# A change to a kernel

A Trainium2 kernel in raw Bass. Each change is traced through the code before it is run; then its result is given, and at the end why.

## The inputs

From the reference program:

~~~python
D_MODEL = 2048
BATCH = 1
SEQ = 256
DEPTH = 2
CHUNK = 64
EPS = 1e-6
D_POOL = D_MODEL // 2
POOL_WINDOWS = (2, 4, 8, 16)
N_POOL_GROUPS = len(POOL_WINDOWS)
POOL_GROUP = D_POOL // N_POOL_GROUPS
D_CONV = D_MODEL // 2
CONV_K = 31
D_AB_IN = D_POOL + 2 * D_CONV
D_SHORT = D_MODEL
SHORT_K = 3
D_FF = 4 * D_MODEL
N_EVEN = (DEPTH + 1) // 2
N_ODD = DEPTH // 2
DEPTH_2 = 1
N_ATT_HEADS = 8
HEAD_DIM = 128
ATT_WIDTH = N_ATT_HEADS * HEAD_DIM
MOBA_BLOCK = 256
MOBA_TOPK = 3
Q_CHUNK = 128
N_SGU_GROUPS = 8
SGU_GROUP_DIM = 128
SGU_WIDTH = N_SGU_GROUPS * SGU_GROUP_DIM
SGU_CHUNK = 128
IN_SPLITS = (ATT_WIDTH, ATT_WIDTH, ATT_WIDTH, ATT_WIDTH,
             SGU_WIDTH, SGU_WIDTH, SGU_WIDTH,
             D_MODEL, D_MODEL)
IN_WIDTH = 4 * ATT_WIDTH + 3 * SGU_WIDTH + 2 * D_MODEL
NEG_INF = -1e30
_drawn_inputs = setup_inputs
def setup_inputs(seed=0):
    out = dict(first_inputs(seed))
    for name, value in second_inputs(seed + 1).items():
        if name != "x":
            out[name + "_2"] = value
    return out
def setup_inputs(seed=0):
    import zlib
    import numpy as np
    out = dict(_drawn_inputs(seed))
    spreads = {}
    factors = {'ffn_pre_g': 2.84,
     'ffn_post_g': 3.299,
     'conv_ln_g': 4.443,
     'conv_ln_b': 5.141,
     'norm_g_2': 8.0,
     'q_norm_g_2': 30.011,
     'k_norm_g_2': 30.722,
     'sgu_norm_g_2': 27.69,
     'b_spatial_2': 5.959}
    for name, (base, spread) in spreads.items():
        noise = np.random.default_rng([zlib.crc32(name.encode()), seed]).standard_normal(out[name].shape)
        drawn = base * np.exp(spread * noise) if base else spread * noise
        out[name] = __import__('jax').numpy.asarray(drawn.astype(out[name].dtype))
    for name, factor in factors.items():
        out[name] = (out[name] * factor).astype(out[name].dtype)
    return out
~~~

## The kernel

This version passes the check below. Parts that the changes do not touch are left out, as marked.

~~~python
import numpy as np
import concourse.bass as bass
from concourse import mybir
from concourse.alu_op_type import AluOpType as ALU
from collections import namedtuple
from contextlib import ExitStack
F32 = mybir.dt.float32
F32R = mybir.dt.float32r
ACT = mybir.ActivationFunctionType
AXIS = mybir.AxisListType
P = 128
TOK = 256
# ... lines 13 to 15 left out
GK = CH // P
# ... lines 17 to 19 left out
CONV_K = 31
# ... lines 21 to 26 left out
HD = 128
HPC = CH // HD
# ... lines 29 to 38 left out
TAP_SLOTS = 2
# ... lines 40 to 43 left out
STEP_K = 2
# ... lines 45 to 48 left out
for _name, _n in (("mix_pre0", 16), ("mix_pre1", 16), ("ffn_pre0", 16), ("ffn_pre1", 16), ("pre2", 16),
                  ("pool_scale", 8), ("conv_b", 8), ("ln_g", 8), ("ln_b", 8), ("b_spatial", 8),
                  ("q_g", 1), ("k_g", 1)):
# ... lines 52 to 64 stand in the diff
C_L0, C_M0, C_L1, C_M1, C_L2 = 0, 14, 62, 78, 126
N_CHUNKS = 160
def up_chunk(layer, b, j):
# ... lines 68 to 70 left out
def chunk_table(t):
# ... lines 72 to 94 left out
    for j in range(NG):
        for k, part in enumerate((1, 2, 0)):
# ... lines 97 to 100 left out
    for r, (part, j) in enumerate(((0, 0), (0, 1), (1, 0), (1, 1), (2, 0), (2, 1), (3, 0), (3, 1), (5, 0), (5, 1),
# ... lines 102 to 134 left out
EARLY_TAPS = 21
DVE_TAPS = []
for _b in (0, 2, 4, 6):
    DVE_TAPS += [(_b, _k) for _k in range(CONV_K)] + [(_b, "join")]
DVE_TAPS += [(7, _k) for _k in range(EARLY_TAPS, CONV_K)] + [(7, "join0"), (7, "join1")]
ACT_TAPS = [(_b, _k) for _b in (1, 3, 5) for _k in range(CONV_K)] + [(7, _k) for _k in range(EARLY_TAPS)]
TAP_FROM, ACT_TAP_TO, DVE_TAP_TO = 11, 55, 58
def taps_at(taps, s, end):
    if not TAP_FROM <= s < end:
        return []
    n, steps = len(taps), end - TAP_FROM
    return taps[n * (s - TAP_FROM) // steps:n * (s + 1 - TAP_FROM) // steps]
def pool_adds(taps):
    last = {1: CONV_K - 1, 3: CONV_K - 1, 5: CONV_K - 1, 7: EARLY_TAPS - 1}
    for b, k in taps:
        if k >= 2 and (k % 2 == 1 or k == last[b]):
            yield b, k // 2
        if k == last[b]:
            yield b, "join"
def pre_fills(p):
    return [("pre", p, 0, tt, h) for tt in range(NT) for h in range(2)] + \
           [("pre", p, g, h) for g in range(1, NG) for h in range(2)]
def turn_order():
    two = range(2)
# ... lines 159 to 165 stand in the diff
    yield from [("ln", tt, h) for tt in two for h in two]
    yield from [("silu", j, h) for j in two for h in two]
    for layer in two:
        yield from pre_fills(1 + 2 * layer)
        yield from [("h", layer, b, j, h) for b in range(NB) for j in two for h in two]
        if layer == 0:
            yield from pre_fills(2)
            for j in range(NG):
                yield from [("cu", j, h) for h in two] + [("bg", j, h) for h in two]
    yield from pre_fills(4)
    yield from [("qk", r, h) for r in range(4) for h in two]
    yield from [("ws", h) for h in two]
    for r in range(8, 14):
        for i in range(8):
            if (r, i) in SGU_AT:
                yield from [("sgu", (r - 11) // 2, tt) for tt in two]
            if (r, i) == (12, 5):
                yield from [("zb", 0, h) for h in two]
            for task, h in att_tasks(PE_ATT_AT, r, i):
                if task == "scores":
                    yield ("sc", h)
                elif task == "values":
                    yield ("av", h)
    yield from [("ao", 0, h) for h in two] + [("zb", 1, h) for h in two] + [("ao", 1, h) for h in two]
    yield from [("merged", g, h) for g in range(NG) for h in two]
def small_banks():
# ... lines 192 to 194 left out
    for key in turn_order():
        if key[0] == "pre" and key[1] > 0 and key[2] in BY_VECTOR:
            continue
        if key[0] not in by_vector or key[1] not in by_vector[key[0]]:
            yield key
class Signal:
    def __init__(self, sem, keys):
        self.sem, self.at, self.said = sem, {k: n + 1 for n, k in enumerate(keys)}, 0
    def of(self, *key):
        return self.at[key]
# ... lines 205 to 208 left out
def build(nc, t):
    ctx = ExitStack()
    with ctx:
        def sbuf(name, cols, dt=F32):
            return ctx.enter_context(nc.sbuf_tensor(name, [P, cols], dt))[:, :]
        def semaphore(name):
            return ctx.enter_context(nc.semaphore(name))
        def signal(name, keys):
            return Signal(semaphore(name), list(keys))
        chunks = chunk_table(t)
        n_steps = [c.nk // STEP_K for c in chunks]
        STAGE = (0, C_M0, C_L1, C_M1, C_L2, N_CHUNKS)
# ... lines 221 to 223 left out
        for first, end in zip(STAGE[:-1], STAGE[1:]):
            rest = first
            if first > 0:
                for half in range(2):
                    SEQ += [(first + n, 2 * half + i) for n in range(3) for i in range(2)]
                for half in range(2, 4):
                    SEQ += [(c, 2 * half + i) for c in (first, first + 1) for i in range(2)]
                SEQ += [(first + 2, i) for i in range(4, 8)]
                rest = first + 3
            while rest < end:
                if rest in (6, 10) or rest in FIRST_DOWN:
                    for half in range(2):
                        SEQ += [(c, 2 * half + i) for c in (rest, rest + 1) for i in range(2)]
# ... lines 237 to 245 left out
        POS = {step: s for s, step in enumerate(SEQ)}
        S0 = [POS[c, 0] for c in range(N_CHUNKS)] + [STEPS]
        S_END = [POS[c, n_steps[c] - 1] + 1 for c in range(N_CHUNKS)]
# ... lines 249 to 265 left out
        par = sbuf("par", N_PAR)
        ident = sbuf("ident", P)
# ... lines 268 to 284 left out
        rows = z_flat[0]
# ... lines 286 to 327 left out
        def par_col(name, k):
            at = (ROWS[name] if name in ROWS else name) + k
            return par[:, at:at + 1]
# ... lines 331 to 342 left out
        par_loaded, first_loaded, pool_w_loaded = (semaphore(n) for n in ("par_loaded", "first_loaded", "pool_w_loaded"))
        gain_loaded, ws_loaded, sgu_loaded, out_written = (
            semaphore(n) for n in ("gain_loaded", "ws_loaded", "sgu_loaded", "out_written"))
        tiles = range(NT)
        two = range(2)
# ... lines 348 to 367 left out
        AUX_N = {k: n for n, k in enumerate(aux)}
        CAST = [k for k in turn_order() if k[0] in ("pre", "mix", "silu", "h", "bg", "ao", "zb", "merged")]
        tile0_done = signal("tile0_done", [(c,) for c in by_token])
# ... lines 371 to 377 stand in the diff
        POOL_ADDS = list(pool_adds(ACT_TAPS))
        tap_made = signal("tap_made", [add for add in POOL_ADDS if add[1] != "join"])
        gate_made = signal("gate_made", [(q, tt) for q in range(4) for tt in tiles])
# ... lines 381 to 424 left out
        top_made = signal("top_made", [(h,) for h in range(HEADS)])
        bias_made = signal("bias_made", [(h,) for h in range(HEADS)])
        inv_made = signal("inv_made", [(h,) for h in range(HEADS)])
# ... lines 428 to 434 stand in the diff
        x_half = signal("x_half", [(p,) for p in range(4)])
        hi_second = signal("hi_second", [(p,) for p in range(1, 5)])
        gained = signal("gained", [(p, n, tt) for p in range(4) for n in range(NG) for tt in tiles])
# ... lines 438 to 447 left out
            took = act_took if evicted_by(c) == "ACT" else dve_took
            return took.sem, took.of(c, tt)
        def aux_done(key):
# ... lines 451 to 458 stand in the diff
                return conv_fed.sem, conv_fed.of(*key)
            said = {"win": pooled_made, "ln": ln_made, "silu": aff_made, "bg": y_made, "sgu": sgu_made, "sc": masked}
            if kind in said:
                return said[kind].sem, said[kind].of(*key[1:])
            return o_made.sem, o_made.of(key[1], 1)
        Z_USES = [("rows",), ("v", 0), ("v", 1), ("v", 2), ("v", 3), ("u", 0), ("p", 0), ("u", 1), ("p", 1), ("n", 0), ("n", 1)]
# ... lines 465 to 472 left out
        for n in range(NG):
            Z_USES += [("ga", n), ("gb", n)]
        Z_N = {k: n for n, k in enumerate(Z_USES)}
# ... lines 476 to 482 stand in the diff
                return c_turned.sem, c_turned.of(*rest)
            if kind == "b":
                return b_turned.sem, b_turned.of(*rest)
            if kind == "ws":
                return ws_turned.sem, ws_turned.of()
            if kind == "qk":
# ... lines 489 to 492 left out
            if kind == "h":
                return turned.sem, turned.of(*rest)
            if kind in by_pe:
                return aux_filled.sem, aux_filled.of(by_pe[kind], *rest, 1)
            if kind == "n":
                return aux_filled.sem, aux_filled.of("silu", 1, 1)
            if kind == "vb_tmp":
                return total_made.sem, total_made.of("vb", *rest)
            if kind == "gelu":
                return gelu_made.sem, gelu_made.of(*rest)
            if kind == "zb_tmp":
                return zb_gated.sem, zb_gated.of(*rest, 1)
            if kind == "ga":
# ... lines 506 to 512 left out
        def aux_bank(*key):
            n = AUX_N[key]
            return bank[4 + (n % (AUX_BANKS - 1) if n < FIRST_FILLS else (n - FIRST_FILLS) % AUX_BANKS)]
# ... lines 516 to 527 left out
        def main_bank(c, tt):
            if c in THIRD:
                return aux_bank("pre", THIRD.index(c) + 1, 0, 0, tt)
# ... lines 531 to 550 left out
        def sync_program(e):
            def load_x(g):
                e.dma_start(x[:, :, g * CH:(g + 1) * CH], x_dram[:, :, g * CH:(g + 1) * CH]).then_inc(x_loaded[g], 16)
            def load_weights(n):
                c, k = load_row[n]
                row = chunks[c].row0 + k * GK * P
# ... lines 557 to 564 left out
                src = w[row:row + GK * P, :].rearrange("(k p) c -> p k c", p=P)
                at_col = 0
                for col, width in pieces:
                    e.dma_start(dst[:, :, at_col:at_col + width], src[:, :, col:col + width]).then_inc(raw_loaded[slot], 16)
                    at_col += width
            def load_rows(n, k):
                c, i = load_row[n]
                row = chunks[c].row0 + (i * GK + k) * P
                dst = w_raw[:, n, k * CH:(k + 1) * CH].rearrange("p (j c) -> p j c", j=2)
                src = chunks[c].w[row:row + P, :].rearrange("p (j c) -> p j c", c=D_POOL)
# ... lines 575 to 580 stand in the diff
                                  ("conv_ln_g", "ln_g"), ("conv_ln_b", "ln_b"), ("q_norm_g_2", "q_g"), ("k_norm_g_2", "k_g")):
                    n = t[name].shape[1] // P
                    e.dma_start(rows[ROWS[key]:ROWS[key] + n, 0:P],
                                t[name].rearrange("l (k p) -> (l k) p", p=P)).then_inc(par_loaded, 16)
# ... lines 585 to 592 stand in the diff
            def load_gain(p):
                src = (t["mix_post_g"][0], t["ffn_post_g"][0], t["mix_post_g"][1], t["ffn_post_g"][1])[p]
                if p == 0:
                    e.wait_ge(aux_filled.sem, aux_filled.of("win", 1, 1))
# ... lines 597 to 626 left out
            for n in range(RAW_SLOTS, LOADS):
# ... lines 628 to 633 left out
                for p, c in enumerate((7, C_M0 + 1, C_L1 + 3, C_M1 + 1)):
# ... lines 635 to 661 left out
        def split_steps(e, stage, one, at):
            first, end = S0[STAGE[stage]], S_END[STAGE[stage + 1] - 1]
            for s in range(first, end - HELD):
                upto = s + AHEAD
                if stage > 0 and s < first + OPEN:
                    upto = min(upto, first + SPLIT_SLOTS - 1)
# ... lines 668 to 670 left out
                yield SEQ[s]
# ... lines 672 to 674 left out
        def split_hi_rows(e, s, k):
            part = slice(k * CH, (k + 1) * CH)
            e.wait_ge(rows_loaded[STEP_K * s + k], 16)
            e.activation(w_hi[:, s, part], raw_step(s)[:, part], ACT.Copy).then_inc(half_hi if k == 0 else hi_made, 1)
        def split_hi(e, s):
# ... lines 680 to 688 left out
            e.activation(w_hi[:, s % SPLIT_SLOTS, :], raw_step(s), ACT.Copy).then_inc(hi_made, 1)
# ... lines 690 to 707 left out
        def step_matmuls(e, c, i, which, done):
# ... lines 709 to 711 left out
            for k in range(STEP_K):
# ... lines 713 to 716 left out
                for tt in which:
                    tok = slice(tt * P, (tt + 1) * P)
                    ps = main_bank(c, tt)
                    first, last = i == 0 and k == 0, i == n - 1 and k == STEP_K - 1
# ... lines 721 to 747 left out
        def matmul_steps(e, stage):
            first, end = S0[STAGE[stage]], S_END[STAGE[stage + 1] - 1]
# ... lines 750 to 754 left out
        def pe_program(e):
            def aux_begin(*key):
                free = aux_free(*key)
                if free is not None:
                    sem, value = free
                    e.wait_ge(sem, value)
                return aux_bank(*key)
            def turn(src, *key, parts=two):
                for h in parts:
# ... lines 764 to 768 left out
                    ins.then_inc(aux_filled(*key, h), 1)
# ... lines 770 to 772 left out
            def turn_tile(p, g, tt):
                for h in two:
# ... lines 775 to 778 left out
                    b4 = aux_begin("pre", p, g, tt, h)
                    for k in two:
                        f = g * CH + (2 * h + k) * P
                        ins = e.transpose(b4[:, k * P:(k + 1) * P], x[:, tt, f:f + P], ident)
                    ins.then_inc(aux_filled("pre", p, g, tt, h), 1)
# ... lines 784 to 804 left out
            def idle_turns(n):
                for _ in range(n):
                    e.transpose(main_bank(1, 1)[:, 0:P], ident, ident)
            e.wait_ge(set_up.sem, set_up.of("ident"))
            idle_turns(12)
            e.wait_ge(first_loaded, 16)
            e.transpose(aux_begin("first")[:, 0:16], first_rows, ident[0:16, 0:16]).then_inc(aux_filled("first"), 1)
            def turn_begun(h):
                e.wait_ge(x_loaded[0] if h else x_begun, 16)
                for k in two:
                    b4 = aux_begin("pre", 0, 0, h, k)
                    for tt in tiles:
                        f = (2 * h + k) * P
                        ins = e.transpose(b4[:, tt * P:(tt + 1) * P], x[:, tt, f:f + P], ident)
                    ins.then_inc(aux_filled("pre", 0, 0, h, k), 1)
            def begun_step(s, between=None):
                hi, lo = halves["A"]
                key = ("pre", 0, s // 2, s % 2)
                for k in two:
# ... lines 824 to 827 left out
                    toks = [(main_bank(0, tt), slice(tt * P, (tt + 1) * P)) for tt in tiles]
# ... lines 829 to 849 left out
            turn_x(0, 2)
            begun_step(3)
            begun_step(4, lambda: turn_x(0, 3, (0,)))
# ... lines 853 to 864 stand in the diff
                    view = aux_begin("vg", q).rearrange("p (k t) -> p k t", k=2)
                    for k in two:
                        for tt in tiles:
                            ins = e.transpose(view[:, k, tt * P:(tt + 1) * P], z[:, z_slot("v", q), tt, k * P:(k + 1) * P], ident)
                    ins.then_inc(aux_filled("vg", q), 1)
                if (c, i) in ((5, 1), (6, 0)):
                    windows(e, aux_begin, c - 5)
                if (c, i) in ((5, 2), (6, 1)):
                    mix_pooled(e, aux_begin, c - 5)
                if (c, i) == (8, 2):
                    e.wait_ge(tap_done.sem, tap_done.of(*DVE_TAPS[-1]))
                    e.wait_ge(tap_added.sem, tap_added.of(*POOL_ADDS[-1]))
                    for tt in tiles:
                        for h in two:
                            b4 = aux_begin("ln", tt, h)
                            for b in range(4):
                                ins = e.transpose(b4[:, b * P:(b + 1) * P], conv_out[:, 4 * h + b, tt * P:(tt + 1) * P], ident)
                            ins.then_inc(aux_filled("ln", tt, h), 1)
# ... lines 883 to 890 left out
            for c, i in matmul_steps(e, 2):
                j, part = divmod(c - C_L1, 3)
# ... lines 893 to 896 left out
            for c, i in matmul_steps(e, 4):
                r = c - C_L2
                if (r, i) in SGU_AT:
# ... lines 900 to 902 left out
                    for tt in tiles:
                        b4 = aux_begin("sgu", j, tt)
                        for k in range(HPC):
                            g = HPC * j + k
                            ins = e.matmul(b4[:, k * HD:(k + 1) * HD], ws_T[:, g, :], vg[:, tt, g * HD:(g + 1) * HD],
                                           start=True, stop=True)
                        ins.then_inc(aux_filled("sgu", j, tt), 1)
# ... lines 910 to 912 left out
                for task, h in att_tasks(PE_ATT_AT, r, i):
                    pe_attention(e, aux_begin, task, h)
            held_steps(N_CHUNKS - 1, (0,))
            held_steps(N_CHUNKS - 1, (1,), step_done)
        def windows(e, aux_begin, j):
# ... lines 918 to 920 left out
            for h in two:
                g = 2 * j + h
                view = aux_begin("win", j, h).rearrange("p (k t) -> p k t", k=2)
                for k in two:
                    f = slice((2 * h + k) * P, (2 * h + k + 1) * P)
# ... lines 926 to 928 left out
                ins.then_inc(aux_filled("win", j, h), 1)
        def mix_pooled(e, aux_begin, j):
            e.wait_ge(pool_w_loaded, 16)
            pooled = z_flat[z_slot("p", j)].rearrange("p (c t) -> p c t", c=GK)
            for h in two:
                g = 2 * j + h
                view = aux_begin("mix", j, h).rearrange("p (k t) -> p k t", k=2)
# ... lines 936 to 940 left out
                ins.then_inc(aux_filled("mix", j, h), 1)
        def pe_attention(e, aux_begin, task, h):
            if task == "scores":
                ps = aux_begin("sc", h)
                e.wait_ge(qk_made.sem, qk_made.of(3, 1))
                e.matmul(ps[:, 0:TOK], q_T[:, h, P:TOK], k_T[:, h, :], start=True, stop=True)
                e.matmul(ps[:, TOK:3 * P], q_T[:, h, 0:P], k_T[:, h, 0:P], start=True,
                         stop=True).then_inc(aux_filled("sc", h), 1)
            elif task == "values":
                b4 = aux_begin("av", h)
# ... lines 951 to 955 left out
                e.matmul(b4[:, HD:2 * HD], both_probs[:, b + 1, :], v_tok[:, 1, c], start=False,
                         stop=True).then_inc(aux_filled("av", h), 1)
        def act_program(e):
# ... lines 959 to 971 left out
            def hi_scaled(buf, kt, gains, *key):
                view = aux_bank(*key).rearrange("p (k t) -> p k t", k=2)
                e.wait_ge(aux_filled.sem, aux_filled.of(*key))
                e.activation(halves[buf][0][:, kt, :], view[:, 0, :], ACT.Copy, scale=gains[0])
                e.activation(halves[buf][0][:, kt + 1, :], view[:, 1, :], ACT.Copy, scale=gains[1]).then_inc(hi_cast(*key), 1)
# ... lines 977 to 991 left out
            def hi_tile(p, g, tt):
                for h in two:
                    b4 = aux_bank("pre", p, g, tt, h)
                    e.wait_ge(aux_filled.sem, aux_filled.of("pre", p, g, tt, h))
                    for k in two:
                        kt = GK * g + 2 * h + k
                        ins = e.activation(halves["A"][0][:, kt, tt * P:(tt + 1) * P], b4[:, k * P:(k + 1) * P],
                                           ACT.Copy, scale=par_col(PRE_COL[p], kt))
                    ins.then_inc(hi_cast("pre", p, g, tt, h), 1)
            def hi_begun(h, k):
                kt = 2 * h + k
                e.wait_ge(aux_filled.sem, aux_filled.of("pre", 0, 0, h, k))
                e.activation(halves["A"][0][:, kt, :], aux_bank("pre", 0, 0, h, k)[:, 0:TOK], ACT.Copy,
                             scale=par_col(FIRST_COL, kt)).then_inc(hi_cast("pre", 0, 0, h, k), 1)
            def hi_plain(buf, group, *key):
                for h in two:
                    view = aux_bank(*key, h).rearrange("p (k t) -> p k t", k=2)
                    kt = GK * group + 2 * h
                    e.wait_ge(aux_filled.sem, aux_filled.of(*key, h))
                    e.activation(halves[buf][0][:, kt:kt + 2, :], view, ACT.Copy).then_inc(hi_cast(*key, h), 1)
# ... lines 1012 to 1026 left out
            def copy_acc(c, n):
                for tt in tiles:
                    wait_chunk(e, c, tt)
                    e.activation(acc[:, tt, n * CH:(n + 1) * CH], main_bank(c, tt), ACT.Copy).then_inc(act_took(c, tt), 1)
# ... lines 1031 to 1048 left out
            e.wait_ge(aux_filled.sem, aux_filled.of("first"))
            e.activation(par[:, FIRST_COL:FIRST_COL + 16], aux_bank("first")[:, 0:16], ACT.Copy).then_inc(par_made("first"), 1)
            e.wait_ge(par_made.sem, par_made.of("first"))
# ... lines 1052 to 1065 left out
            for c, i in split_steps(e, 0, split_hi, at):
# ... lines 1067 to 1069 left out
                if c in (4, 5) and last:
                    to_z(c, ACT.Copy, "u", c - 4)
                if 6 <= c < 10 and last:
                    copy_acc(c, c - 6)
                if c >= 10 and last:
                    squares(0, c - 10, 0)
# ... lines 1076 to 1093 stand in the diff
                    e.wait_ge(sem, value)
                    pooled = z_flat[z_slot("p", j)].rearrange("p (c t) -> p c t", c=GK)
                    for h in two:
                        e.wait_ge(aux_filled.sem, aux_filled.of("win", j, h))
                        e.activation(pooled[:, 2 * h:2 * h + 2, :], aux_bank("win", j, h).rearrange("p (k t) -> p k t", k=2),
                                     ACT.Copy).then_inc(pooled_made(j, h), 1)
# ... lines 1100 to 1116 left out
            for c, i in split_steps(e, 2, split_hi, at):
                j, part = divmod(c - C_L1, 3)
                last = i == n_steps[c] - 1
                if j < NG and last and part == 0:
                    to_z(c, ACT.Copy, "c", j)
                if j < NG and last and part == 2:
                    to_z(c, ACT.Copy, "b", j)
# ... lines 1124 to 1128 left out
                if (c, i) in GATED_AT:
                    j = GATED_AT.index((c, i)) + 1
                    for h in two:
                        kt = GK * (j - 1) + 2 * h
                        e.wait_ge(y_made.sem, y_made.of(j - 1, h))
                        e.activation(halves["B"][0][:, kt:kt + 2, :], short_out[:, 2 * h:2 * h + 2, :],
                                     ACT.Copy).then_inc(hi_cast("bg", j - 1, h), 1)
# ... lines 1136 to 1138 left out
            for c, i in split_steps(e, 4, split_hi, at):
                r = c - C_L2
                if i == n_steps[c] - 1:
                    if r < 4:
                        to_z(c, ACT.Copy, "qk", r)
                        act_square(e, z[:, z_slot("qk", r), :, :], (act_took.sem, act_took.of(c, 1)), "qk", r)
                    elif r < 6:
                        j = r - 4
                        scaled(c, lambda tt: v_tok[:, tt, j * CH:(j + 1) * CH], ACT.Copy,
# ... lines 1148 to 1162 left out
                    elif r < 30 and (r - 14) % 4 < 2:
                        n, part = divmod(r - 14, 4)
                        to_z(c, ACT.Sigmoid, ("ga", "gb")[part], n)
                early(4, c, i)
                for q in range(4):
                    if since(c, i, C_L2 + q) == sum(QK_TURNS[q]):
                        dst, name = ((q_T, "q_g"), (k_T, "k_g"))[q // 2]
                        for h in two:
# ... lines 1171 to 1173 left out
                            e.activation(out, out, ACT.Copy, scale=par_col(name, 0)).then_inc(qk_made(q, h), 1)
# ... lines 1175 to 1184 left out
                if (r, i) == ZB_AT:
                    e.wait_ge(zb_turned.sem, zb_turned.of())
                    for h in two:
                        e.activation(halves["B"][0][:, 3 * GK + 2 * h:3 * GK + 2 * h + 2, :], zb_T[:, 2 * h:2 * h + 2, :],
                                     ACT.Copy).then_inc(hi_cast("zb", 1, h), 1)
# ... lines 1190 to 1196 left out
                if (r, i) in AO_AT:
                    j = AO_AT.index((r, i))
                    e.wait_ge(ao_turned.sem, ao_turned.of(j))
                    for h in two:
                        kt = GK * j + 2 * h
                        e.activation(halves["B"][0][:, kt:kt + 2, :], side_T[j][:, 2 * h:2 * h + 2, :],
                                     ACT.Copy).then_inc(hi_cast("ao", j, h), 1)
                if (r, i) in MERGED_AT:
# ... lines 1205 to 1207 left out
                    for h in two:
                        kt = GK * g + 2 * h
                        e.activation(halves["A"][0][:, kt:kt + 2, :], side_T[g][:, 2 * h:2 * h + 2, :],
                                     ACT.Copy).then_inc(hi_cast("merged", g, h), 1)
# ... lines 1212 to 1254 left out
        def act_silu(e, j):
# ... lines 1256 to 1259 left out
            for h in two:
                kt = GK * (2 + j) + 2 * h
                e.wait_ge(silu_made.sem, silu_made.of(j, h))
                e.activation(halves["B"][0][:, kt:kt + 2, :], silu_parts(h)[0], ACT.Copy).then_inc(hi_cast("silu", j, h), 1)
        def act_mlp(e, at, to_z, copy_acc, squares, early, layer):
            p = 1 + 2 * layer
            for c, i in split_steps(e, p, split_hi, at):
# ... lines 1267 to 1278 left out
                for b in range(NB):
                    for j in two:
                        if POS[c, i] == TURN_AT[layer, b, j] + hidden_steps(b):
                            e.wait_ge(turned.sem, turned.of(layer, b, j))
                            for h in two:
                                kt = GK * ((2 * b + j) % NG) + 2 * h
                                e.activation(halves["B"][0][:, kt:kt + 2, :], h_T[:, 2 * h:2 * h + 2, :],
                                             ACT.Copy).then_inc(hi_cast("h", layer, b, j, h), 1)
        def act_square(e, src, ready, kind, j):
# ... lines 1288 to 1299 left out
            e.activation(out, src, ACT.Square).then_inc(square_made(kind, j), 1)
# ... lines 1301 to 1316 left out
        def dve_program(e):
# ... lines 1318 to 1398 left out
            def update(p, g, tt):
                c = slice(g * CH, (g + 1) * CH)
# ... lines 1401 to 1404 left out
            def update_first(p, tt):
                e.wait_ge(root_made.sem, root_made.of("post", p, tt))
                e.wait_ge(gained.sem, gained.of(p, 0, tt))
                for h in two:
                    c = slice(2 * P * h, 2 * P * (h + 1))
# ... lines 1410 to 1464 left out
            split_to(e, split_lo, at, BEGIN)
            lo_half(0, NG - 1, 1)
            for c, i in split_steps(e, 0, split_lo, at):
# ... lines 1468 to 1476 stand in the diff
                        kt = 4 * j + 2 * h
                        lo_scaled("B", kt, [par_col("pool_scale", kt + k) for k in two], "mix", j, h)
                if c < 4 and i == n_steps[c] - 1:
# ... lines 1480 to 1493 left out
            for c, i in split_steps(e, 2, split_lo, at):
                j, part = divmod(c - C_L1, 3)
# ... lines 1496 to 1535 left out
            for c, i in split_steps(e, 4, split_lo, at):
# ... lines 1537 to 1572 left out
                if 0 <= n < ZB_TURNS:
                    if n == 0:
                        e.wait_ge(zb_gated.sem, zb_gated.of(1, 1))
                        e.wait_ge(aux_filled.sem, aux_filled.of("av", HEADS - 1))
# ... lines 1577 to 1601 left out
                for q in range(4):
                    first_step, steps = QK_TURNS[q]
                    n = since(c, i, C_L2 + q) - first_step
                    if 0 <= n < steps:
                        if n == 0:
                            e.wait_ge(normed.sem, normed.of("qk", q))
                        first = HPC * (q % 2)
# ... lines 1609 to 1611 left out
                for j, (last, steps) in enumerate((((14, 1), 8), ((15, 7), 10))):
                    n = POS[c, i] - (S0[C_L2 + last[0]] + last[1] + 1 - steps)
                    if 0 <= n < steps:
                        if n == 0:
                            e.wait_ge(o_made.sem, o_made.of(HPC * j + HPC - 1, 1))
                            e.wait_ge(aux_filled.sem, aux_filled.of("sgu", 1, 1))
# ... lines 1618 to 1657 left out
        def dve_tap(e, b, k):
            out, n = conv_out[:, b, :], tap_done.of(b, k)
            if k == "join":
                e.wait_ge(tap_done.sem, tap_done.of(b, CONV_K - 1))
# ... lines 1662 to 1669 left out
            first = 0 if b < 7 else EARLY_TAPS
            src, w, sums = conv_in[:, b, k:k + TOK], par_col(COL_CONV, 8 * k + b), tap_sums[(k - first) % 2]
            if k == first:
                e.wait_ge(conv_fed.sem, conv_fed.of("vg", b // 2))
            if k < first + 2 and b > 0:
# ... lines 1675 to 1677 left out
            elif k < first + 2:
                e.tensor_scalar(sums, src, w, None, ALU.mult).then_inc(tap_done(b, k), 1)
            else:
                e.wait_ge(tap_done.sem, tap_done.of(b, k - 2))
                e.scalar_tensor_tensor(out if b < 7 and k == CONV_K - 1 else sums, src, w, sums, ALU.mult,
                                       ALU.add).then_inc(tap_done(b, k), 1)
        def dve_norm(e, mean):
            def stats(tt, h):
                e.wait_ge(aux_filled.sem, aux_filled.of("ln", tt, h))
                e.bn_stats(cols(12, "ln", tt)[:, 6 * h:6 * h + 6], aux_bank("ln", tt, h)).then_inc(ln_stats(tt, h), 1)
# ... lines 1688 to 1705 left out
        def dve_silu(e, j):
            for h in two:
                a = silu_parts(h)[0]
                view = aux_bank("silu", j, h).rearrange("p (k t) -> p k t", k=2)
                e.wait_ge(aux_filled.sem, aux_filled.of("silu", j, h))
# ... lines 1711 to 1725 left out
        def turn_blocks(e, src, dst, n, steps=TURN_STEPS):
            for m in range(16 * n // steps, 16 * (n + 1) // steps):
                tok, feat = (slice(32 * q, 32 * q + 32) for q in divmod(m, 4))
# ... lines 1729 to 1734 stand in the diff
                if (b, j) != (0, 0):
                    before = (b, j - 1) if j > 0 else (b - 1, 1)
                    e.wait_ge(lo_cast.sem, lo_cast.of("h", layer, *before, 1))
# ... lines 1738 to 1768 left out
        def short_conv(e, j, h):
            if h == 0:
                e.wait_ge(lo_cast.sem, lo_cast.of("bg", j - 1, 1) if j > 0 else lo_cast.of("h", 0, NB - 1, 1, 1))
                e.wait_ge(set_up.sem, set_up.of("spad"))
                e.wait_ge(c_turned.sem, c_turned.of(j))
            for k in range(SHORT_K):
                for b in (2 * h, 2 * h + 1):
                    src, out = short_in[:, b, k:k + TOK], short_out[:, b, :]
                    w = par_col(COL_SHORT, k * (D // P) + GK * j + b)
# ... lines 1778 to 1798 left out
        def dve_proj(e, r):
            n, part = divmod(r - 14, 4)
            c = C_L2 + r
            s = z_slot(("ga", "gb")[part - 2], n)
            for tt in tiles:
# ... lines 1804 to 1806 left out
                if part == 2:
                    e.wait_ge(aux_filled.sem, aux_filled.of("sc", HEADS - 1))
# ... lines 1809 to 1811 left out
        def dve_out(e, c, tt):
            g = c - C_L2 - 30
            sl = slice(g * CH, (g + 1) * CH)
            wait_chunk(e, c, tt)
            e.tensor_tensor(x[:, tt, sl], main_bank(c, tt), x[:, tt, sl], ALU.add).then_inc(dve_took(c, tt), 1)
        def dve_head_sums(e, mean, kind, j):
            sums = cols(NT * HPC, "headsums", kind, j)
            e.wait_ge(square_made.sem, square_made.of(kind, j))
            e.reduce_sum(sums.rearrange("p (t h) -> p t h", t=NT),
                         (qk_squares if kind == "qk" else z[:, z_slot("vb_tmp", j), :, :]).rearrange(
                             "p t (h c) -> p t h c", h=HPC),
                         axis=AXIS.X).then_inc(total_made(kind, j), 1)
            e.wait_ge(total_made.sem, total_made.of(kind, j))
            mean(sums, HD, kind, j)
        def dve_head_scale(e, src, kind, j):
            factors = cols(NT * HPC, "root", kind, j)
            e.wait_ge(root_made.sem, root_made.of(kind, j))
# ... lines 1829 to 1832 left out
            ins.then_inc(normed(kind, j), 1)
        def dve_sgu(e, j, tt):
            u, b4 = z_slot("ub", j), aux_bank("sgu", j, tt)
            e.wait_ge(gelu_made.sem, gelu_made.of(10 + 2 * j))
            e.wait_ge(aux_filled.sem, aux_filled.of("sgu", j, tt))
# ... lines 1838 to 1842 left out
        def turn_probs(e, pair, n):
            if n == 0:
                e.wait_ge(exp_made.sem, exp_made.of(2 * pair + 1))
                if pair > 0:
                    e.wait_ge(aux_filled.sem, aux_filled.of("av", 2 * pair - 1))
            for m in range(16 * n // PAIR_TURNS, 16 * (n + 1) // PAIR_TURNS):
                here, there = (slice(32 * q, 32 * q + 32) for q in divmod(m, 4))
# ... lines 1850 to 1852 left out
        def dve_attention(e, task, h):
# ... lines 1854 to 1858 left out
            if task == "scores":
                top = cols(2, "top", h)
                e.wait_ge(set_up.sem, set_up.of("mask2"))
                e.wait_ge(aux_filled.sem, aux_filled.of("sc", h))
                if h >= 2:
                    e.wait_ge(probs_made.sem, probs_made.of(h // 2 - 1))
                e.tensor_tensor(s, aux_bank("sc", h)[:, 0:3 * P], mask, ALU.add).then_inc(masked(h), 1)
# ... lines 1866 to 1873 left out
            elif task == "values":
                c = slice(h * HD, (h + 1) * HD)
                e.wait_ge(aux_filled.sem, aux_filled.of("av", h))
                e.wait_ge(inv_made.sem, inv_made.of(h))
                for n in two:
                    e.scalar_tensor_tensor(att[:, n, c], aux_bank("av", h)[:, n * HD:(n + 1) * HD],
                                           cols(2, "inv", h)[:, n:n + 1], att[:, n, c], ALU.mult, ALU.mult).then_inc(o_made(h, n), 1)
        def pool_program(e):
# ... lines 1882 to 1885 left out
            def gain(p, n, tt):
                out, c = acc[:, tt, n * CH:(n + 1) * CH], slice(n * CH, (n + 1) * CH)
# ... lines 1888 to 1913 left out
            e.memset(ident, 0.0).then_inc(set_up("ident0"), 1)
            e.wait_ge(set_up.sem, set_up.of("ident0"))
            e.affine_select(out=ident, in_=ident, compare_op=ALU.not_equal, fill=1.0, base=0, pattern=[[-1, P]],
                            channel_multiplier=1).then_inc(set_up("ident"), 1)
            e.memset(neg_half, -0.5).then_inc(set_up("half"), 1)
            e.memset(mask, 0.0).then_inc(set_up("mask0"), 1)
            e.wait_ge(set_up.sem, set_up.of("mask0"))
            for n in (1, 2):
                v = mask[:, n * P:(n + 1) * P]
# ... lines 1923 to 1928 stand in the diff
                    ins = e.memset(v, 1.0 / w)
                    ins.then_inc(band_steps, 1)
                    said += 1
# ... lines 1932 to 1945 left out
                    e.tensor_tensor(v[:, 0:P], v[:, 0:P], ident, ALU.subtract).then_inc(band_made, 1)
            e.wait_ge(set_up.sem, set_up.of("half"))
# ... lines 1948 to 1956 left out
            e.memset(short_in[:, :, 0:SPAD], 0.0).then_inc(set_up("spad"), 1)
# ... lines 1958 to 1967 left out
            for j in two:
                root(NT * HPC, "root", "vb", j)
                row = sgu_row.unsqueeze(1).to_broadcast([P, HPC, HD])
                e.wait_ge(normed.sem, normed.of("vb", j))
                for tt in tiles:
                    v3 = vg[:, tt, j * CH:(j + 1) * CH].rearrange("p (h c) -> p h c", h=HPC)
                    e.tensor_tensor(v3, v3, row, ALU.mult).then_inc(vg_made(j, tt), 1)
# ... lines 1975 to 1987 left out
        def pool_add(e, b, m):
# ... lines 1989 to 1995 left out
            taps = tap_slots[(tap_made.of(b, m) - 1) % TAP_SLOTS]
            if (b, 2 * m + 1) in ACT_TAPS:
                both = conv_out[:, b:9:8 - b, :]
                e.tensor_tensor(both, both, taps.rearrange("p (k t) -> p k t", k=2), ALU.add).then_inc(tap_added(b, m), 1)
            else:
                e.tensor_tensor(out, out, taps[:, 0:TOK], ALU.add).then_inc(tap_added(b, m), 1)
# ... lines 2002 to 2042 left out
~~~

## The check

Each version is built for the chip and then run in the instruction-level simulator with its race detector on. The run must end, and the outputs must be finite and agree with the reference within bounds. A version can fail by a data race, a semaphore race, a deadlock, NaN or inf, wrong values, a read of memory that it has not written, or a refusal by the build. The simulator fills memory that was never written with NaN and refuses most reads of bytes that still belong to an earlier tile.

## Change 1, to the kernel above

~~~diff
--- before.py
+++ after.py
@@ -52,13 +52,12 @@
     ROWS[_name] = _at
     _at += _n
 N_ROWS = _at
-CONV_ROWS = CONV_K * 1024 // P // 2
+CONV_ROWS = (P, CONV_K * 1024 // P - P)
 SHORT_ROWS = SHORT_K * D // P
-COL_CONV = N_ROWS
-COL_SHORT = COL_CONV + 2 * CONV_ROWS
-FIRST_COL = COL_SHORT + SHORT_ROWS
+COL_CONV = P
+COL_SHORT = 3 * P
+FIRST_COL = 4 * P
 N_PAR = FIRST_COL + 16
-ROW_BLOCKS = (N_ROWS, CONV_ROWS, CONV_ROWS, SHORT_ROWS)
 PRE_COL = (FIRST_COL, ROWS["ffn_pre0"], ROWS["mix_pre1"], ROWS["ffn_pre1"], ROWS["pre2"])
 Chunk = namedtuple("Chunk", "w row0 nk col0 buf group0 halves by_token")
 QUARTER = 256
@@ -159,7 +158,6 @@
     yield from [("first",)]
     yield from [("pre", 0, 0, h, k) for h in two for k in two]
     yield from [("pre", 0, g, h) for g in range(1, NG) for h in two]
-    yield from [("rows",)]
     yield from [("vg", q) for q in range(4)]
     for j in two:
         yield from [("win", j, h) for h in two] + [("mix", j, h) for h in two]
@@ -371,7 +369,7 @@
         aux_filled = signal("aux_filled", aux)
         act_took = signal("act_took", [(c, tt) for c in range(N_CHUNKS) if evicted_by(c) == "ACT" for tt in tiles])
         sum_made = signal("sum_made", [(p, n, tt) for p in range(4) for n in range(NG) for tt in tiles])
-        par_made = signal("par_made", [("first",)] + [("rows", b) for b in range(4)])
+        par_made = signal("par_made", [("first",)] + [("rows", n) for n in two])
         hi_cast = signal("hi_cast", CAST)
         stat_made = signal("stat_made", [(p, tt) for p in range(5) for tt in tiles])
         conv_fed = signal("conv_fed", [("vg", q) for q in range(4)])
@@ -428,7 +426,7 @@
         o_made = signal("o_made", [(h, n) for h in range(HEADS) for n in two])
         out_made = dve_took
         last_half = semaphore("last_half")
-        set_up = signal("set_up", [("ident0",), ("ident",), ("half",), ("mask0",), ("mask1",), ("mask2",), ("pad",), ("spad",)])
+        set_up = signal("set_up", [("ident0",), ("ident",), ("half",), ("mask0",), ("mask1",), ("mask2",), ("pad",), ("rows",), ("spad",)])
         band_made = semaphore("band_made")
         root_made = signal("root_made", ROOTS)
         tap_added = signal("tap_added", POOL_ADDS)
@@ -451,8 +449,6 @@
             kind = key[0]
             if kind == "first":
                 return par_made.sem, par_made.of("first")
-            if kind == "rows":
-                return par_made.sem, par_made.of("rows", 3)
             if kind in ("pre", "mix", "zb", "merged"):
                 return lo_cast.sem, lo_cast.of(*key)
             if kind == "vg":
@@ -476,7 +472,7 @@
         def z_done(key):
             kind, rest = key[0], key[1:]
             if kind == "rows":
-                return aux_filled.sem, aux_filled.of("rows")
+                return par_made.sem, par_made.of("rows", 1)
             if kind == "v":
                 return aux_filled.sem, aux_filled.of("vg", *rest)
             if kind == "c":
@@ -575,6 +571,7 @@
                 first, col = divmod(chunks[c].col0, D_POOL)
                 e.dma_start(dst, src[:, first:first + 2, col:col + QUARTER]).then_inc(rows_loaded[n * GK + k], 16)
             def load_params():
+                e.wait_ge(set_up.sem, set_up.of("rows"))
                 e.dma_start(rows[0:32, 0:P], t["mix_pre_g"].rearrange("l (k p) -> (l k) p", p=P)).then_inc(par_loaded, 16)
                 e.dma_start(rows[32:64, 0:P], t["ffn_pre_g"].rearrange("l (k p) -> (l k) p", p=P)).then_inc(par_loaded, 16)
                 for name, key in (("norm_g_2", "pre2"), ("pool_scale", "pool_scale"), ("conv_b", "conv_b"),
@@ -585,8 +582,8 @@
                 e.dma_start(rows[ROWS["b_spatial"]:ROWS["b_spatial"] + 8, 0:P], t["b_spatial_2"][0, :, :]).then_inc(par_loaded, 16)
                 taps = t["conv_w"].rearrange("l k (b p) -> (l k b) p", p=P)
                 for h in two:
-                    e.dma_start(rows[0:CONV_ROWS, (1 + h) * P:(2 + h) * P],
-                                taps[h * CONV_ROWS:(h + 1) * CONV_ROWS, :]).then_inc(par_loaded, 16)
+                    e.dma_start(rows[0:CONV_ROWS[h], (1 + h) * P:(2 + h) * P],
+                                taps[h * P:h * P + CONV_ROWS[h], :]).then_inc(par_loaded, 16)
                 e.dma_start(rows[0:SHORT_ROWS, 3 * P:4 * P],
                             t["sc_conv_w"].rearrange("l k (b p) -> (l k b) p", p=P)).then_inc(par_loaded, 16)
                 e.dma_start(sgu_row, t["sgu_norm_g_2"].to_broadcast([P, HD])).then_inc(sgu_loaded, 16)
@@ -853,12 +850,6 @@
             turn_x(0, 3, (1,))
             begun_step(5)
             for c, i in matmul_steps(e, 0):
-                if (c, i) == (0, 6):
-                    e.wait_ge(par_loaded, 16 * 13)
-                    b4 = aux_begin("rows")
-                    for b, n in enumerate(ROW_BLOCKS):
-                        ins = e.transpose(b4[:, b * P:b * P + n], rows[0:n, b * P:(b + 1) * P], ident[0:n, 0:n])
-                    ins.then_inc(aux_filled("rows"), 1)
                 if 1 <= c <= 4 and i == 2:
                     q = c - 1
                     e.wait_ge(dve_took.sem, dve_took.of(q, 1))
@@ -1076,18 +1067,13 @@
                     squares(0, c - 10, 1)
                 if (c, i) == (0, 6):
                     statistics(0)
-                    e.wait_ge(aux_filled.sem, aux_filled.of("rows"))
-                    col = 0
-                    for b, n in enumerate(ROW_BLOCKS):
-                        e.activation(par[:, col:col + n], aux_bank("rows")[:, b * P:b * P + n],
-                                     ACT.Copy).then_inc(par_made("rows", b), 1)
-                        col += n
                 if 1 <= c <= 4 and i == 2:
                     q = c - 1
                     e.wait_ge(set_up.sem, set_up.of("pad"))
                     e.wait_ge(aux_filled.sem, aux_filled.of("vg", q))
                     e.activation(conv_in[:, 2 * q:2 * q + 2, PAD:], aux_bank("vg", q).rearrange("p (k t) -> p k t", k=2),
                                  ACT.Copy).then_inc(conv_fed("vg", q), 1)
+                    e.wait_ge(par_made.sem, par_made.of("rows", 1))
                 if (c, i) in ((5, 1), (6, 0)):
                     j = c - 5
                     sem, value = z_free("p", j)
@@ -1468,9 +1454,12 @@
                 if c >= 10 and i == n_steps[c] - 1:
                     finish_last(0, c - 10)
                 if (c, i) == (0, 6):
+                    e.wait_ge(par_loaded, 16 * 13)
+                    turn_rows(e, 0)
                     statistics(0)
-                if (c, i) == (0, 7):
-                    e.wait_ge(par_made.sem, par_made.of("rows", 3))
+                if (c, i) == (1, 2):
+                    turn_rows(e, 1)
+                    e.wait_ge(par_made.sem, par_made.of("rows", 1))
                 if (c, i) in ((5, 2), (6, 1)):
                     j = c - 5
                     for h in two:
@@ -1729,6 +1718,13 @@
                 ins = e.transpose(dst[feat, :, :].rearrange("p k (t c) -> p t k c", t=NT)[:, :, :, tok],
                                   src[tok, :, :].rearrange("p t (k c) -> p t k c", k=GK)[:, :, :, feat])
             return ins
+        def turn_rows(e, n):
+            blocks = 4 - n
+            for m in range(8 * n, 8 * n + 8):
+                row, col = (slice(32 * q, 32 * q + 32) for q in divmod(m, 4))
+                ins = e.transpose(par[col, 0:blocks * P].rearrange("p (k r) -> p k r", k=blocks)[:, :, row],
+                                  rows[row, 0:blocks * P].rearrange("p (k c) -> p k c", k=blocks)[:, :, col])
+            ins.then_inc(par_made("rows", n), 1)
         def turn_hidden(e, layer, b, j, n):
             if n == 0:
                 e.wait_ge(squared.sem, squared.of(layer, b, j, 1))
@@ -1923,6 +1919,7 @@
                 e.affine_select(out=v, in_=v, compare_op=ALU.is_ge, fill=-1e30, base=0, pattern=[[-1, P]],
                                 channel_multiplier=1).then_inc(set_up(f"mask{n}"), 1)
             e.memset(conv_in[:, :, 0:PAD], 0.0).then_inc(set_up("pad"), 1)
+            e.memset(rows[:, 0:4 * P], 0.0).then_inc(set_up("rows"), 1)
             said = 0
             for g, w in enumerate(WINDOWS):
                 for v, width, edge in ((band0[:, g, 0:reach(g)], reach(g), True), (band1[:, g, :], P, False)):
~~~

### Trace

1. The hunks in order.
- Constants: `CONV_ROWS = (128, 120)`, since 31·1024/128 = 248; `COL_CONV` 128, `COL_SHORT` 384, `FIRST_COL` 512, `N_PAR` 528; `ROW_BLOCKS` goes.
- `turn_order`: `("rows",)` leaves the aux fills; later keys of `AUX_N` drop by one.
- `par_made`: keys first = 1, rows 0 = 2, rows 1 = 3.
- `set_up`: gains `rows` = 8; `spad` becomes 9.
- `aux_done`: the `rows` case goes.
- `z_done("rows")`: now `par_made.of("rows", 1)`.
- `load_params`: waits on `set_up` 8; tap loads split 128 and 120.
- PE: four transposes and the `par_loaded` wait go.
- ACT: four copies into `par` go; a wait on `par_made` 3 is added after the `vg` copy.
- DVE: `par_loaded` wait and `turn_rows(e, 0)` at (0, 6); `turn_rows(e, 1)` and a wait at (1, 2).
- `turn_rows`: eight transposes of 32×32 blocks per call, `rows` to `par`.
- Pool: `memset` of `rows[:, 0:512]`.

2. Do the transposes cover every column that `par_col` reads? `N_ROWS` = 5·16 + 5·8 + 2 = 122, under 128. For n = 0, `blocks` = 4, m = 0..7: m = 0 gives row 0:32, col 0:32; m = 5 gives row 32:64, col 32:64; m = 7 gives row 32:64, col 96:128. For n = 1, `blocks` = 3, m = 8..15: rows 64:96 and 96:128, each against four col slices. Block 3 holds `SHORT_ROWS` = 3·2048/128 = 48 rows, inside rows 0:64, so leaving it out of n = 1 loses nothing. Columns 448:512 of `par` stay unwritten; the highest short read is 384 + 2·16 + 15 = 431.

3. Tap index. `dve_tap` reads `par_col(COL_CONV, 8 * k + b)`. The source row of `(l k b)` is 8k + b. Rows 0..127 land in block 1, columns 128..255. Rows 128..247 land in block 2 as rows 0..119, columns 256..375. The last tap, k = 30, b = 7, is 128 + 247 = 375, and `taps[128:248]` ends exactly at 248. The mapping is continuous.

4. Unwritten bytes of `rows`. The transposes read rows 122..127 of block 0, 120..127 of block 2 and 48..63 of block 3, which no DMA fills. The `memset` zeroes all 128 partitions × 512 columns. Order: Pool memset, `set_up` 8, sync wait, DMAs, `par_loaded` 208, DVE reads. The DMA count is 2 + the named loop + 1 + 2 + 1; the kernel prints seven names in the loop (`pre2`, `pool_scale`, `conv_b`, `ln_g`, `ln_b`, `q_g`, `k_g`), which gives 13. Only the full 208 is waited on, so all data has landed.

5. `set_up` counts. Pool increments in the order ident0, ident, half, mask0, mask1, mask2, pad, rows, spad, matching the key list. `pad` and `rows` memsets are adjacent with no wait, and Pool cores can run ahead of each other. Each increment fires on completion of all eight cores, and each core works in order, so 8 implies both memsets finished. They write different tensors. The next Pool instruction is a memset of `band0`; whether it aliases `z_flat[0]` lies in lines left out.

6. Can the new sync wait close a cycle? The printed Pool lines before the memset wait only on `set_up` itself, so 8 arrives without any DMA. Sync is delayed, not blocked for ever.

7. `par_made` now has two incrementing engines: ACT gives 1, DVE gives 2 and 3. Can the wait `par_made.of("first")` be met by DVE's increment? DVE reaches (0, 6) after `lo_half(0, NG - 1, 1)` and the `split_lo` steps. ACT posts `hi_made` and `hi_cast` for those only after its own `e.wait_ge(par_made.sem, par_made.of("first"))`, which stands before its casts and its loop. The bodies of `split_lo` and `lo_half` are left out; the low half is by its naming formed after the high half, but that wait is not printed. The waits on value 3 need all three increments whatever their order, so they have one meaning. `aux_done("first")` waits on 1 in PE for a bank refilled within the first `pre` fills, which precede the matmul steps.

8. Legality of the DVE transpose. The Trainium skill, page "VectorE: DVE Perf Modes", states that this path transposes 32×32 blocks SBUF to SBUF. Each instruction has 32 partitions starting at 0, 32, 64 or 96, later dims stepping within the partition, and one SBUF input, so the two-input quadrant hang cannot start from it. The eight outputs of a call are disjoint (partition slice × row slice), and n = 0 and n = 1 differ in row slice. One increment sits on the last instruction; the Trainium skill, page "PSUM — Partial Sum Buffer", gives the VectorE queue as strict FIFO. `FIRST_COL` columns 512:528 lie outside the written range.

9. Readers of `par` on DVE. The old wait at (0, 7) becomes a wait at (1, 2), directly after the producer. Between them, does DVE read the new columns? Taps begin at `TAP_FROM` = 11. Chunk 0 has steps up to i = 7, so eight steps, positions 0..7; in stage 0 `SEQ` pairs only chunks 6 and 10 with the next, so (1, 2) is position 10. The wait at step 10 comes before the first tap at step 11 in either placement inside the loop body. `dve_tap` also waits on `conv_fed.of("vg", 0)`, posted at ACT's (1, 2). `pool_scale` is read at (5, 2), later.

10. Readers on ACT. Before, ACT wrote `par` itself. Now it waits on 3 at (1, 2), position 10, before `ACT_TAPS` from position 11. `hi_begun` and `PRE_COL[0]` read `FIRST_COL` only. Is there a cycle? DVE reaches (1, 2) needing ACT's split for steps up to 10 + `AHEAD`. Lines 668 to 670, where `split_steps` issues them, stand before `yield SEQ[s]`, so ACT has issued the same range before it waits. DVE's chunk evictions before that point need PE steps whose halves are already made. PE at (1, 2) waits on `dve_took.of(0, 1)`, posted at (0, 7) or earlier than step 10. No printed wait points back.

11. Reuse of `z_flat[0]`. `Z_USES` starts with `("rows",)`; the next use of that slot waits on `z_done`, now `par_made` 3, posted by the last reader. If that use were `("v", 0)`, DVE at (0, 7) would wait on its own later instruction. That needs a single z slot, yet `ga` and `gb` are both live as gates, and `("u", 0)` is read while `("p", 0)` is filled. With two or more slots the earliest reuse is `("v", 1)` at (1, 7), after (1, 2).

12. Aux banks. `aux_bank` and `AUX_N` derive from the key list, and `vg` 0 takes the index `rows` had. `FIRST_FILLS` and `aux_free` are left out. Fills before `rows` keep their numbers, so the early three-bank rotation is unchanged when `FIRST_FILLS` counts only them. Later keys shift together for writer and reader. The removed PE wait on `par_loaded` guarded only `rows` reads.

13. Weighing. No printed line gives a race, a cycle or a wrong index. The riskiest new access is the read of `par` tap columns by ACT at step 11 after DVE's write at step 10, closed by `e.wait_ge(par_made.sem, par_made.of("rows", 1))` on both engines. Next come the two-engine count on `par_made` and the shifted bank rotation, whose deciding lines are not printed. The forecast is a pass.

Verdict before the run: it passes the check (chance of passing: 72 in 100).

### Result

The version passed the check. It also gave the right result on a Trainium2 chip.

## Why change 1 passed

A near version failed with a data race:

~~~text
RaceCondition: Serialization hazard (Pool instruction with Q7 core 6 writing SBUF partitions 96-111 then Pool instruction with Q7 core 0 writing SBUF partitions 96-111): the earlier instruction is Pool instruction #12 and engine Pool is only synchronized with Pool instructions through #9 when the current instruction issues; two Q7 cores both reading, or both writing, the same 16 SBUF partitions at the same time can corrupt data and hang the Pool engine (seen on trn2 hardware). Make the Pool engine wait for the earlier instruction's completion before it issues the current one.
Earlier instruction:
[cut]
~~~

From that version to this one:

~~~diff
--- before.py
+++ after.py
@@ -427,5 +427,5 @@
         out_made = dve_took
         last_half = semaphore("last_half")
-        set_up = signal("set_up", [("ident0",), ("ident",), ("half",), ("mask0",), ("mask1",), ("mask2",), ("pad",), ("rows", 0), ("rows", 1), ("spad",)])
+        set_up = signal("set_up", [("ident0",), ("ident",), ("half",), ("mask0",), ("mask1",), ("mask2",), ("pad",), ("rows",), ("spad",)])
         band_made = semaphore("band_made")
         root_made = signal("root_made", ROOTS)
@@ -572,5 +572,5 @@
                 e.dma_start(dst, src[:, first:first + 2, col:col + QUARTER]).then_inc(rows_loaded[n * GK + k], 16)
             def load_params():
-                e.wait_ge(set_up.sem, set_up.of("rows", 1))
+                e.wait_ge(set_up.sem, set_up.of("rows"))
                 e.dma_start(rows[0:32, 0:P], t["mix_pre_g"].rearrange("l (k p) -> (l k) p", p=P)).then_inc(par_loaded, 16)
                 e.dma_start(rows[32:64, 0:P], t["ffn_pre_g"].rearrange("l (k p) -> (l k) p", p=P)).then_inc(par_loaded, 16)
@@ -1920,6 +1920,5 @@
                                 channel_multiplier=1).then_inc(set_up(f"mask{n}"), 1)
             e.memset(conv_in[:, :, 0:PAD], 0.0).then_inc(set_up("pad"), 1)
-            e.memset(rows[96:P, 0:3 * P], 0.0).then_inc(set_up("rows", 0), 1)
-            e.memset(rows[32:64, 3 * P:4 * P], 0.0).then_inc(set_up("rows", 1), 1)
+            e.memset(rows[:, 0:4 * P], 0.0).then_inc(set_up("rows"), 1)
             said = 0
             for g, w in enumerate(WINDOWS):
~~~

The easiest place to break was the new Pool instruction, `e.memset(rows[:, 0:4 * P], 0.0)`. It starts at partition 0 and spans all 128, so each Q7 core writes its own 16 partitions. The near version zeroed only partial ranges, `rows[96:P, 0:3 * P]` and `rows[32:64, 3 * P:4 * P]`, with no wait between them and the `pad` memset just before.

The deciding rule comes from the message: two Q7 cores writing the same 16 SBUF partitions at once is a hazard, and it is judged by partition group, not by bytes. Core 6 on partitions 96-111 fits a full-range instruction, likely one just before, such as the `conv_in[:, :, 0:PAD]` memset or an `affine_select`. Core 0 on 96-111 fits the memset starting at 96. The excerpt is cut, so which full-range instruction is #12 is only likely; among the printed lines only the memset of `rows[96:P, 0:3 * P]` starts at partition 96.

The Trainium skill, page "GPSIMD Engine Reference", says consecutive Pool instructions are no barrier between cores. The unwaited `pad` memset also stands in the passing kernel, where every printed memset starts at partition 0, so the core-to-partition map does not change. The near version on a chip: not run.

The trace in hindsight. The forecast was right, partly by a wrong cause. Step 5 cleared the adjacent memsets with "They write different tensors"; the near version's memsets also write tensors other than `conv_in`, yet it failed. The protection is the start at partition 0; step 4 noted the full 128-partition range only for coverage. Steps 2 to 4 and 9 to 10 carried the data path, and their numbers recount: 122, 375, 431, 13 DMAs, 208.

Step 7 rested on unprinted waits in `split_lo` and `lo_half`, step 10 on unprinted lines of `split_steps`, step 11 on a guessed slot count, and step 12 on `FIRST_FILLS`. The pass settles the two-engine `par_made` count, the bank shift and the `band0` aliasing for the checker.

To carry over. When a Pool instruction is added next to unwaited Pool instructions, check its start partition and range against its neighbours', not only whether the tensors differ. A range starting away from partition 0 can put a different Q7 core on the same 16 partitions.
